# A change to a kernel

A Trainium2 kernel in raw Bass. Each change is traced through the code before it is run; then its result is given, and at the end why.

## The inputs

From the reference program:

~~~python
D_MODEL = 1024
BATCH = 1
SEQ = 256
DEPTH = 1
D_RNN = D_MODEL
N_LRU_BLOCKS = 16
LRU_BLOCK = D_RNN // N_LRU_BLOCKS
CONV_WIDTH = 4
LRU_C = 8.0
N_HEADS = 16
HEAD_DIM = 64
N_KV_GROUPS = 4
HEADS_PER_GROUP = N_HEADS // N_KV_GROUPS
D_ATTN = N_HEADS * HEAD_DIM
D_KV = N_KV_GROUPS * HEAD_DIM
CMP_LEN = 32
CMP_STRIDE = 16
CMP_HIDDEN = 256
SEL_LEN = 64
SEL_TOPK = 16
WINDOW = 512
Q_BLOCK = 64
FORCE_SCORE = 1e4
R_SEL = SEL_LEN // CMP_STRIDE
R_CMP = CMP_LEN // CMP_STRIDE
ALIBI_MAX_BIAS = 8.0
D_FF = 2816
D_PLE = 256
NORM_EPS = 1e-6
_IN_SIZES = (D_RNN, D_RNN, D_ATTN, D_KV, D_KV, D_KV, D_KV, D_KV, D_KV, 3 * N_HEADS, D_MODEL, D_MODEL)
D_IN = sum(_IN_SIZES)
IN_SPLITS = tuple(int(c) for c in np.cumsum(_IN_SIZES)[:-1])
DEPTH_2 = 2
N_A_LAYERS = DEPTH_2 // 2
N_B_LAYERS = DEPTH_2 - N_A_LAYERS
DN_ALPHA = (2.0 * DEPTH_2) ** 0.25
DN_BETA = (8.0 * DEPTH_2) ** -0.25
LN_EPS = 1e-5
HEAD_NORM_EPS = 1e-6
MIX_WIDTH = D_MODEL
MEM_LEN = 256
MEM_HEADS = 4
def setup_inputs(seed=0):
    out = dict(first_inputs(seed))
    for name, value in second_inputs(seed + 1).items():
        if name != "x":
            out[name + "_2"] = value
    return out
def setup_inputs(seed=0):
    import zlib
    import numpy as np
    out = dict(_drawn_inputs(seed))
    spreads = {}
    factors = {'lru_ba': 8.0,
     'lru_bx': 6.978,
     'cmp_pos_k': 24.531,
     'cmp_pos_v': 4.184,
     'ple_b_gate': 8.0,
     'a_b_gate_2': 8.0,
     'a_norm_g_2': 20.153}
    for name, (base, spread) in spreads.items():
        noise = np.random.default_rng([zlib.crc32(name.encode()), seed]).standard_normal(out[name].shape)
        drawn = base * np.exp(spread * noise) if base else spread * noise
        out[name] = jnp.asarray(drawn.astype(out[name].dtype))
    for name, factor in factors.items():
        out[name] = (out[name] * factor).astype(out[name].dtype)
    return out
~~~

## The kernel

This version passes the check below. Parts that the changes do not touch are left out, as marked.

~~~python
from contextlib import ExitStack
import numpy as np
import concourse.bass as bass
from concourse import mybir
# ... lines 5 to 11 stand in the diff
P = 128
D = 1024
S = 256
NT = S // P
NK = D // P
SLOT = 1024
RING = 8
PAIR = 2
NEG = -1e30
HEADS, HD, GROUPS = 16, 64, 4
NCMP = 15
# ... lines 23 to 25 left out
GH, GDK, GDV = 4, 96, 192
# ... lines 27 to 41 left out
SPLITS = 4
# ... lines 43 to 78 left out
def add(table, slot, name, *what):
    table.setdefault(slot, []).append((name, what))
# ... lines 81 to 117 left out
def act_steps():
# ... lines 119 to 124 left out
    for slot, (part, l, t, h) in routing_parts():
        if part == "pairs":
            add(steps, slot + 1, "gate_exp", l, t, h, TH)
# ... lines 128 to 166 left out
    for slot, (part, l, t, h) in routing_parts():
# ... lines 168 to 263 left out
    state.update(bank=0, of=4)
    plan_steps(pipelined(len(MEM_UNITS)), "mem", "0", 2)
    plan("gla_r", 4, "act", [4, 5, 6, 7])
    state.update(bank=0, of=8)
# ... lines 268 to 278 left out
    state.update(bank=0, of=2)
# ... lines 280 to 319 left out
    before, last = [], {}
# ... lines 321 to 354 left out
def weight_slots(a):
    w_in = a["w_in"][0]
    cuts = dict(xr=(0, 1024), gr=(1024, 2048), q=(2048, 3072), kc=(3072, 3328), vc=(3328, 3584),
                ks=(3584, 3840), vs=(3840, 4096), kw=(4096, 4352), vw=(4352, 4608), g=(4608, 4656),
# ... lines 359 to 402 left out
    w = w.reshape(-1, PAIR, P, SLOT).transpose(0, 2, 1, 3).reshape(-1, P, PAIR * SLOT)
    return w, ffn_slot
def constant_columns(a):
    i = np.arange(P)[:, None]
    cols = {}
    def put(name, x):
# ... lines 409 to 411 left out
        cols[name] = full
# ... lines 413 to 417 left out
    put("g_ffn", col(a["norm_ffn_pre"][0]))
# ... lines 419 to 442 left out
    return cols
# ... lines 444 to 454 left out
def build(nc, x_in, memT_in, weights, consts, where, rows_in, peer_uv, out):
    ids, drains, banks, before, freed_count = job_plan()
# ... lines 457 to 460 left out
    with ctx:
# ... lines 462 to 464 left out
        def sem(name):
            if name not in named:
                named[name] = ctx.enter_context(nc.semaphore(name))
            return named[name]
        ring = sb("weight_ring", [P, RING, SLOT])
# ... lines 470 to 472 left out
        xT = sb("xT", [P, NK, S])
# ... lines 474 to 476 left out
        with ExitStack() as inner:
# ... lines 478 to 480 left out
            x_split_r = place("x_split", NK * 2 * S)
            w_split_r = place("w_split", SPLITS * 2 * SLOT)
            act_split_r = place("act_split", 3 * 2 * S)
        arena = sb("arena", [P, ARENA])
        ps = [ctx.enter_context(nc.psum_tensor(f"bank{b}", [P, 512], F32)) for b in range(8)]
        def c(name, *dims):
            lo, hi = where[name]
            v = cst[:, lo:hi]
            if len(dims) == 2:
                v = v.rearrange("p (a b) -> p a b", a=dims[0])
            if len(dims) == 3:
                v = v.rearrange("p (a b c) -> p a b c", a=dims[0], b=dims[1])
            return v
        def area(lo, *dims):
            n = int(np.prod(dims))
            assert lo + n <= ARENA, (lo, dims)
            v = arena[:, lo:lo + n]
            if len(dims) == 2:
                v = v.rearrange("p (a b) -> p a b", a=dims[0])
            if len(dims) == 3:
                v = v.rearrange("p (a b c) -> p a b c", a=dims[0], b=dims[1])
            if len(dims) == 4:
                v = v.rearrange("p (a b c d) -> p a b c d", a=dims[0], b=dims[1], c=dims[2])
            return v
# ... lines 505 to 530 left out
        stat = area(small + 1102, 128)
        lam_t = area(small + 1230, 10, NK)
        att_nm = area(small + 1310, 3, 2)
        att_sum = area(small + 1316, 3, 2)
        att_rec = area(small + 1322, 3, 2)
        cmp_st = area(small + 1328, NT, 4, HEADS)
        mem_nm, mem_sum, mem_rec = (area(small + 1328 + 6 * n, 3, 2) for n in range(3))
        assert small + 1328 + 128 <= ARENA
        gate_s = [area(256 * b, S) for b in range(2)]
        act_T = area(512, S)
        up_s = [area(1280 + 256 * b, S) for b in range(2)]
# ... lines 542 to 548 stand in the diff
        gf = area(2048, GH * S)
        ge = area(3072, GH * S)
        gb = area(4096, GH * S)
        geb = area(5120, GH * S)
        gt = area(6144, GH * S)
        gkt = area(7168, GH, S)
        gke = area(8192, GH, S)
        scan_mask = area(9216, GH * S)
        kendT = area(10240, NT, GH, GDK)
        attnT = area(11008, NT, GH, CH)
# ... lines 559 to 592 left out
        tile_xT = xT[:, 0:4, :].rearrange("p k s -> p (k s)").rearrange("p (k s) -> p k s", k=NK)
        tile_mixT = xT[:, 4:8, :].rearrange("p k s -> p (k s)").rearrange("p (k s) -> p k s", k=NK)
# ... lines 595 to 600 left out
        def wait_filled(e, key):
            e.wait_ge(sem("psum_filled"), ids[key] + 1)
        def wait_drained(e, key):
            n = ids[key]
            e.wait_ge(sem("drained_by_" + drains[n]), freed_count[n])
        def bank(key):
            return ps[banks[ids[key]]]
        def counter(e):
            count, pending = {}, {}
            def done(ins, name, n=1):
                ins.then_inc(sem(name), n)
                count[name] = count.get(name, 0) + n
                pending[name] = count[name]
                return ins
            def settle():
                for name, v in pending.items():
                    e.wait_ge(sem(name), v)
                pending.clear()
            return done, settle, count
# ... lines 620 to 631 left out
        FFN_SLOT = where["ffn_slot"]
# ... lines 633 to 636 left out
        def _(pe):
            def next_weights():
                n = wt["n"]
                pe.wait_ge(sem(f"weights_loaded{n % RING // PAIR}"), 16 * (n // RING + 1))
# ... lines 641 to 643 left out
                return ring[:, n % RING, :]
            def held_weights(i):
                n = wt["n"] + i
                pe.wait_ge(sem(f"weights_loaded{n % RING // PAIR}"), 16 * (n // RING + 1))
                return ring[:, n % RING, :]
# ... lines 649 to 651 left out
            def mm(o, lhsT, rhs, start, stop, end=False, turn=False):
# ... lines 653 to 655 left out
                elif wt["owed"]:
                    wt["owed"] -= 1
                    ins.then_inc(sem("weight_free"), 1)
# ... lines 659 to 673 left out
            def token_rows(stage_name, lhs, nk, n, parts, tiles=NT):
                bs = [begin((stage_name, i)) for i in range(tiles * len(parts))]
                per = max(1, SLOT // n)
# ... lines 677 to 684 left out
            def turn_tokens(stage_name, src, ready, count):
                for i in range(4):
# ... lines 687 to 690 left out
                    for n in range(4):
                        k = 4 * (i % 2) + n
                        mm(b[:, n * P:(n + 1) * P], src[:, t, k * P:(k + 1) * P], ident, True, True, end=n == 3, turn=True)
            half = [(0, 512), (512, 512)]
            pe.sem_inc(sem("weight_free"), RING)
# ... lines 696 to 698 left out
            columns("xr", NK, xT)
            for n in "kv":
                columns(n + "c", 2, xT)
            columns("k_sel", 2, xT)
            columns("k_win", 2, xT)
# ... lines 704 to 712 left out
            token_rows("v_sw", xT, NK, 512, [(0, 512)])
            w = next_weights()
            b = begin(("nsa_gate", 0))
            for t in range(NT):
                for k in range(NK):
                    mm(b[:, t * 48:(t + 1) * 48], xT[:, k, t * P:(t + 1) * P], w[:, k * 48:(k + 1) * 48],
                       k == 0, k == NK - 1, end=(t == 1 and k == NK - 1))
            for n in "kv":
                bs = [begin(("hid_" + n, h)) for h in range(2)]
                wait_drained(pe, (n + "c", 0))
                for lp in range(16):
                    if lp % 4 == 0:
                        w = next_weights()
                    src = cmp_in[n][lp // 8].rearrange("p g (c l) -> p g c l", l=8)
                    rhs = src[:, :, lp // 8:lp // 8 + NCMP, lp % 8]
# ... lines 728 to 731 left out
            columns("q", NK, xT)
# ... lines 733 to 753 left out
            columns("att_gate", 2 * NZ0, xT)
# ... lines 755 to 763 left out
            for kind, u in attention_order():
                b = begin(("att_" + kind, u))
                if kind == "gate":
                    for i in range(2):
                        w = next_weights()
                        for k in range(NK):
                            mm(b[:, i * S:(i + 1) * S], w[:, k * P:(k + 1) * P], xT[:, k, :], k == 0, k == NK - 1,
# ... lines 771 to 774 left out
                h64 = slice(s * HD, (s + 1) * HD)
# ... lines 776 to 803 left out
            wt["owed"] += 1
            turn_tokens("xT_ffn", xn, "xn_ready", [3, 4])
            first_slot = wt["n"]
            assert first_slot == FFN_SLOT
            down = [begin(("ffn_down", i)) for i in range(4)]
            def split_mm(o, lhsT, rhs, start, stop, end=False, used=False):
                ins = pe.matmul(o, lhsT, rhs, start=start, stop=stop)
                if end:
                    ins.then_inc(sem("psum_filled"), 1)
                elif used:
# ... lines 814 to 827 stand in the diff
                                 end=k == NK - 1)
                else:
                    pe.wait_ge(sem("act_split"), f + 1)
                    for t in range(NT):
                        for h in range(2):
                            for i, (a, v) in enumerate(((0, 0), (0, 1), (1, 0))):
                                split_mm(down[2 * t + h][:, :], act_split[f % 3][:, a, t * P:(t + 1) * P],
                                         w[:, v, h * 512:(h + 1) * 512], f == 0 and i == 0, f == NF - 1 and i == 2,
                                         end=f == NF - 1 and i == 2, used=i == 0 and t == 0 and h == 0)
            wt["n"] += len(ffn_order())
# ... lines 838 to 841 left out
            token_rows("ple_gate", xT, NK, D, half)
            token_rows("ple_proj", c("pT", 2, S), 2, D, half)
            for l in range(1):
                turn_tokens("xT_in0", x, "x_ready", [3, 4])
                wait_drained(pe, ("xT_in0", 3))
                columns("gla_q", GH, xT, GDK)
                columns("gla_k", GH, xT, GDK)
                b = begin(("gla_g1", 0))
                w = next_weights()
                for k in range(NK):
                    mm(b[0:16, 0:S], w[:, k * 16:(k + 1) * 16], xT[:, k, :], k == 0, k == NK - 1, end=k == NK - 1)
# ... lines 853 to 859 left out
                columns("qm0", 2, xT)
                parts = [(0, 384), (384, 384)]
                token_rows("gla_v", xT, NK, GH * GDV, parts)
# ... lines 863 to 877 left out
                for n in range(NCH - 1):
                    o = slice((n % 2) * CH, (n % 2 + 1) * CH)
# ... lines 880 to 885 left out
                def memory(kind, u):
                    m, t = MEM_UNITS[u]
                    if kind == "score":
                        for s in range(2):
                            b = begin(("mem_score0", 2 * u + s))
                            h64 = slice(s * HD, (s + 1) * HD)
# ... lines 892 to 899 left out
                    if kind == "value":
                        b = begin(("mem_value0", 2 * u))
                        wait_drained(pe, ("mem_turn0", 2 * u))
                        for s in range(2):
                            h64 = slice(s * HD, (s + 1) * HD)
# ... lines 905 to 911 left out
                for k in range(NK):
                    w = next_weights()
                    for t in range(NT):
                        for h, (lo, width) in enumerate(parts):
                            mm(bs[2 * t + h][:, 0:width], xT[:, k, t * P:(t + 1) * P], w[:, lo:lo + width], k == 0,
# ... lines 917 to 923 left out
                for t in range(NT):
                    for hp in range(2):
                        b = begin(("gla_o", 2 * t + hp))
                        for par in range(2):
                            n = 2 * t + par
                            o = slice(par * CH, (par + 1) * CH)
                            for i in range(2):
                                h = 2 * hp + i
                                vcol = slice(h * GDV, (h + 1) * GDV)
# ... lines 933 to 945 left out
            def out_tile(t, ks):
                for k in ks:
# ... lines 948 to 1155 left out
        def _(sp):
# ... lines 1157 to 1161 left out
            with sp.Fori(0, pairs // per) as i:
                for s in range(per):
                    sp.wait_ge(sem("weight_free"), i * RING + PAIR * (s + 1))
                    sp.dma_start(ring[:, PAIR * s:PAIR * (s + 1), :].rearrange("p a n -> p (a n)"),
                                 weights[bass.ds(i * per + s, 1), :, :].rearrange("a p n -> p (a n)"))\
                      .then_inc(sem(f"weights_loaded{s}"), 16)
            for n in range(pairs // per * per, pairs):
                s = n % per
                sp.wait_ge(sem("weight_free"), PAIR * (n + 1))
                sp.dma_start(ring[:, PAIR * s:PAIR * (s + 1), :].rearrange("p a n -> p (a n)"),
                             weights[n:n + 1, :, :].rearrange("a p n -> p (a n)")).then_inc(sem(f"weights_loaded{s}"), 16)
# ... lines 1173 to 1177 left out
        def _(act):
            done, settle, count = counter(act)
# ... lines 1180 to 1184 left out
            def two(src):
                return src.rearrange("p (a s) -> p a s", a=2)
            def root(o, i, scale, eps, name):
                settle()
                done(act.activation(o, i, ACT.Sqrt, bias=c("eps")[:, eps:eps + 1], scale=scale), name)
# ... lines 1190 to 1207 left out
            def drain_mem_k(l):
                drain((f"mem_k{l}", 0), [(mem_k[:, l, :, :], two(bank((f"mem_k{l}", 0))[:, :]), ACT.Copy, {})])
            def drain_mem_v(l):
                for mt in range(2):
                    key = (f"mem_v{l}", mt)
                    drain(key, [(mem_v[:, l, mt, :], bank(key)[:, 0:256], ACT.Copy, {})])
# ... lines 1214 to 1216 left out
            def turned_tile(stage_name):
                for i in range(2):
                    key = (stage_name, i)
                    drain(key, [(tile_xT[:, 4 * i:4 * i + 4, :], bank(key)[:, :].rearrange("p (a s) -> p a s", a=4),
                                 ACT.Copy, {})])
            def drain_gate(n):
                dst, f = [(gma, ACT.Sigmoid if n < NZ0 else ACT.Copy), (gr, ACT.Copy), (gmr, ACT.Copy)][n // 4]
                i = n % 4
                drain(("att_gate", n), [(dst[:, 2 * i:2 * i + 2, :], two(bank(("att_gate", n))[:, :]), f, {})])
                if n in (3, 7, 11):
                    settle()
                    v = dst[:, 2 * NZ0 if n == 3 else 0:, :].rearrange("p k s -> p (k s)")
                    done(act.activation(v, v, ACT.Gelu_apprx_tanh if n == 7 else ACT.Sigmoid), "gates_shaped")
            def turned(stage_name):
                for i in range(4):
                    key = (stage_name, i)
                    drain(key, [(xT[:, 4 * (i % 2):4 * (i % 2) + 4, (i // 2) * P:(i // 2 + 1) * P],
                                 bank(key)[:, :].rearrange("p (a s) -> p a s", a=4), ACT.Copy, {})])
            rms_of_x(True)
            act.wait_ge(sem("lam_abs"), 1)
            done(act.activation(lam_t[:, 1, :], lam_t[:, 0, :], ACT.Exp, scale=-1.0), "lam_exp")
            act.wait_ge(sem("lam_w"), 1)
            done(act.activation(lam_t[:, 3, :], lam_t[:, 2, :], ACT.Ln), "lam_ln")
            for i in range(4):
                act.wait_ge(sem("pad_zeroed"), 1)
                drain(("xr", i), [(xr_pad[:, 2 * i:2 * i + 2, 3:], two(bank(("xr", i))[:, :]), ACT.Copy, {})])
            for n, br in (("k_sel", 0), ("k_win", 1)):
                drain((n, 0), [(kT[br][:, :, :], two(bank((n, 0))[:, :]), ACT.Copy, {})])
# ... lines 1245 to 1250 left out
            settle()
            for j in range(NK):
                done(act.activation(lru_t[:, j, :], lru_a[:, j, :], ACT.Tanh, scale=lam_t[:, 8, j:j + 1]), "lru_tanh")
            settle()
            for j in range(NK):
                done(act.activation(lru_a[:, j, :], lru_a[:, j, :], ACT.Exp, scale=lam_t[:, 9, j:j + 1]), "lru_exp")
            for t in range(NT):
                drain(("v_sw", t), [(v_sw[:, t, :], bank(("v_sw", t))[:, :], ACT.Copy, {})])
# ... lines 1259 to 1261 left out
            done(act.activation(lru_t.rearrange("p a s -> p (a s)"), lru_t.rearrange("p a s -> p (a s)"), ACT.Sqrt,
                                scale=2.0), "lru_root")
# ... lines 1264 to 1267 left out
            for i in range(4):
                drain(("q", i), [(qT[:, 2 * i:2 * i + 2, :], two(bank(("q", i))[:, :]), ACT.Copy,
                                  dict(scale=HD ** -0.5))])
# ... lines 1271 to 1276 left out
            for i in range(8):
# ... lines 1278 to 1280 left out
                drain(key, [(cmp_PT[0:NCMP, q4 * 4:q4 * 4 + 4, t * P:(t + 1) * P],
                             bank(key)[0:NCMP, :].rearrange("p (a s) -> p a s", a=4), ACT.Copy, {})])
            for kind, u in attention_order():
# ... lines 1284 to 1291 left out
                if kind == "turn":
                    n = 2 * (UNITS[u][2] + 1)
                    drain(key, [(att_PT[u % 2][:, 0:n, :], b[:, 0:n * P].rearrange("p (a s) -> p a s", a=n), ACT.Copy,
                                 {})])
            squares_of_product("mix_out")
            for t in range(NT):
                act.wait_ge(sem("post_sum"), t + 1)
                root(stat[:, 16 + t:17 + t], stat[:, 12 + t:13 + t], 1.0 / D, 0, "post_rms")
            for t in range(NT):
                act.wait_ge(sem("x_mixed"), t + 1)
                done(act.activation(xn[:, t, :], x[:, t, :], ACT.Square, accum_out=stat[:, t:t + 1]), "act_step")
                root(stat[:, 2 + t:3 + t], stat[:, t:t + 1], 1.0 / D, 0, "rms_ready")
# ... lines 1304 to 1313 stand in the diff
                if kind == "down":
                    continue
                wait_filled(act, ("ffn_" + kind, f))
                if f >= 2:
                    act.wait_ge(sem("act_split"), f - 1)
                dst = gate_s if kind == "gate" else up_s
                done(act.activation(dst[f % 2], bank(("ffn_" + kind, f))[:, S:2 * S], ACT.Copy), "ffn_low")
                if kind == "up":
                    wait_drained(act, ("ffn_gate", f))
                    done(act.activation(gate_s[f % 2], gate_s[f % 2], ACT.Silu), "ffn_silu")
# ... lines 1324 to 1328 left out
            turned("xT_ple")
# ... lines 1330 to 1334 left out
            turned("xT_in0")
            for name, dst, scale in (("gla_q", gq, GDK ** -0.5), ("gla_k", gk, 1.0)):
                for i in range(2):
                    drain((name, i), [(dst[0:GDK, 2 * i:2 * i + 2, :], two(bank((name, i))[0:GDK, :]), ACT.Copy,
                                       dict(scale=scale))])
            drain(("gla_g1", 0), [(g1T[0:16, :], bank(("gla_g1", 0))[0:16, 0:S], ACT.Copy, {})])
            act.wait_ge(sem("gla_abs"), 1)
            done(act.activation(ge[0:GDK], ge[0:GDK], ACT.Exp, scale=-1.0), "act_step")
            settle()
            done(act.activation(ge[0:GDK], ge[0:GDK], ACT.Ln, bias=c("eps")[0:GDK, 2:3]), "gla_softplus")
            drain(("qm0", 0), [(qmT[:, :, :], two(bank(("qm0", 0))[:, :]), ACT.Copy, dict(scale=HD ** -0.5))])
            act.wait_ge(sem("gla_cumsum"), 1)
            done(act.activation(geb[0:GDK], gb[0:GDK], ACT.Exp), "gla_exp")
            done(act.activation(gf[0:GDK], gb[0:GDK], ACT.Exp, scale=-1.0), "gla_exp")
            act.wait_ge(sem("gla_tail"), 1)
            done(act.activation(gt[0:GDK], gt[0:GDK], ACT.Exp), "gla_exp")
            for i in range(4):
                t, h = i // 2, i % 2
                drain(("gla_v", i), [(gv[:, t, h * 384:(h + 1) * 384], bank(("gla_v", i))[:, 0:384], ACT.Copy, {})])
            for kind, u in pipelined(len(MEM_UNITS)):
# ... lines 1355 to 1359 left out
                if kind == "turn":
                    drain(key, [(mem_PT[u % 2][:, :, :], bank(key)[:, :].rearrange("p (a s) -> p a s", a=4),
                                 ACT.Copy, {})])
# ... lines 1363 to 1365 left out
            for i in range(4):
                wait_filled(act, ("gla_o", i))
                for h in range(2):
# ... lines 1369 to 1371 left out
                    settle()
                if i % 2:
                    root(stat[:, 32 + 2 * i - 2:36 + 2 * i - 2], stat[:, 20 + 2 * i - 2:24 + 2 * i - 2], 1.0 / GDV, 0, "gla_rms")
            for t in range(NT):
                for i, n in enumerate((4, 2)):
                    key = (f"gla_mixT_{t}", i)
                    drain(key, [(mixT[:, 4 * i:4 * i + n, t * P:(t + 1) * P],
                                 bank(key)[:, 0:n * P].rearrange("p (a s) -> p a s", a=n), ACT.Copy, {})])
            def turned_peer_tile(t):
                for i in range(2):
                    key = (f"xT_peer0_{t}", i)
                    drain(key, [(xT[:, 4 * i:4 * i + 4, t * P:(t + 1) * P],
                                 bank(key)[:, :].rearrange("p (a s) -> p a s", a=4), ACT.Copy, {})])
            def head_tile(h, t):
                key = (f"peer_q0_{h}_{t}", 0)
                drain(key, [(pq[h][:, :, t * P:(t + 1) * P], bank(key)[:, 0:2 * P].rearrange("p (a s) -> p a s", a=2),
                             ACT.Copy, {})])
            def head_tile_keys(h, t):
                key = (f"peer_s0_{h}_{t}", 0)
                drain(key, [(sc[t][:, 2 * h:2 * h + 2, :], bank(key)[:, 0:2 * P].rearrange("p (a s) -> p a s", a=2),
                             ACT.Copy, {})])
            def head(h):
                key = (f"peer_q0_{h}", 0)
                drain(key, [(pq[h % 2], two(bank(key)[:, :]), ACT.Copy, {})])
            def head_keys(h):
                key = (f"peer_s0_{h}", 0)
                drain(key, [(sc[t][:, 2 * h:2 * h + 2, :],
                             bank(key)[:, t * 2 * P:(t + 1) * 2 * P].rearrange("p (a s) -> p a s", a=2),
                             ACT.Copy, {}) for t in range(NT)])
# ... lines 1401 to 1404 left out
            def gate_diagonal(n):
# ... lines 1406 to 1411 left out
                done(act.activation(gate_diag[n % 2], ident, ACT.Copy, scale=w[:, s:s + 1]), "gate_diag")
            def weighted(n):
# ... lines 1414 to 1422 left out
                done(act.activation(diag[n % DIAGS], gate_diag[n % 2], ACT.Copy, scale=hdot[:, s:s + 1]), "diag_ready")
            def blocks(key, dst, n, width=P, **kw):
                drain(key, [(dst, bank(key)[:, 0:n * width].rearrange("p (a s) -> p a s", a=n), ACT.Copy, kw)])
# ... lines 1426 to 1439 left out
            for n in range(SLOTS + 2 * LATER):
                for name, what in ACT_STEPS.get(n, []):
# ... lines 1442 to 1465 left out
                    if name == "dil_v":
                        o, = what
                        for h in range(2):
                            key = (f"dil_v_{o}", h)
                            size = S if h else 512
                            drain(key, [(dv[:, o, h * 512:h * 512 + size], bank(key)[:, 0:size], ACT.Copy, {})])
# ... lines 1472 to 1531 left out
        def _(dve):
            done, settle, count = counter(dve)
            def step(ins, name="dve_step"):
                done(ins, name)
                settle()
# ... lines 1537 to 1539 left out
            def turned(stage_name, gain):
                for i in range(4):
                    key = (stage_name, i)
                    wait_filled(dve, key)
                    ks = slice(4 * (i % 2), 4 * (i % 2) + 4)
                    done(dve.tensor_tensor(xT[:, ks, (i // 2) * P:(i // 2 + 1) * P],
                                           bank(key)[:, :].rearrange("p (a s) -> p a s", a=4),
                                           c(gain)[:, ks].unsqueeze(2).to_broadcast([P, 4, P]), ALU.mult),
                         "drained_by_dve")
# ... lines 1549 to 1553 left out
            def post_norm(stage_name, first, g, name):
# ... lines 1555 to 1559 left out
                for t in range(NT):
                    dve.wait_ge(sem("post_rms"), first + t + 1)
                    step(dve.reciprocal(stat[:, 18 + t:19 + t], stat[:, 16 + t:17 + t]))
                    for h in range(2):
                        key = (stage_name, 2 * t + h)
                        cols = slice(h * 512, (h + 1) * 512)
                        step(dve.scalar_tensor_tensor(tmp_tok[:, t, cols], bank(key)[:, :], stat[:, 18 + t:19 + t],
                                                      gain[:, cols], ALU.mult, ALU.mult), "drained_by_dve")
# ... lines 1568 to 1621 left out
            def experts(l, t, h, size):
# ... lines 1623 to 1636 left out
                high, low = sel_a[:, 0:size], sel_b[:, 0:size]
# ... lines 1638 to 1652 left out
            def add_to_x(stage_name, t):
                for h in range(2):
                    key = (stage_name, h)
                    wait_filled(dve, key)
                    cols = slice(h * 512, (h + 1) * 512)
                    done(dve.scalar_tensor_tensor(x[:, t, cols], x[:, t, cols], ALPHA, bank(key)[:, :], ALU.mult,
                                                  ALU.add), "drained_by_dve")
                settle()
                statistics(t)
            def dil_soft(o, u):
# ... lines 1663 to 1665 left out
                for part in range(o + 1):
# ... lines 1667 to 1669 left out
                    done(dve.scalar_tensor_tensor(
                        E[:, lo:lo + n, :], bank(key)[:, 0:n * nk].rearrange("p (g k) -> p g k", g=n),
                        P ** -0.5, mask[:, lo:lo + n, :], ALU.mult, ALU.add), "drained_by_dve")
# ... lines 1673 to 1679 left out
            def mem_soft(o, m):
                for s in range(2):
                    key = (f"mem_score1_{o}_{m}_{s}", 0)
                    wait_filled(dve, key)
                    done(dve.tensor_copy(mem1_E[m][:, s, :], bank(key)[:, 0:S]), "drained_by_dve")
# ... lines 1685 to 1693 left out
            def mixed(key, k):
                wait_filled(dve, key)
                done(dve.tensor_copy(tile_mixT[:, k, :], bank(key)[:, 0:P]), "drained_by_dve")
# ... lines 1697 to 1715 left out
            turned("xT_mix", "g_mix")
            wait_drained(dve, ("xr", 3))
            cw = c("conv_w", 4, NK)
            for k in range(4):
                for j in range(NK):
                    src = xr_pad[:, j, k:k + S]
                    if k == 0:
                        done(dve.tensor_scalar(xc[:, j, :], src, cw[:, k, j:j + 1], c("conv_b")[:, j:j + 1],
                                               ALU.mult, ALU.add), "dve_step")
                    else:
                        done(dve.scalar_tensor_tensor(xc[:, j, :], src, cw[:, k, j:j + 1], xc[:, j, :], ALU.mult,
                                                      ALU.add), "dve_step")
                settle()
            dve.sem_inc(sem("conv_done"), 1)
            dve.wait_ge(sem("consts_loaded"), 16)
            for n in "kv":
                key = (n + "c", 0)
                wait_filled(dve, key)
                for g in range(GROUPS):
                    for par in range(2):
                        ch = slice(par * HD, (par + 1) * HD)
                        src = bank(key)[(g % 2) * HD:(g % 2 + 1) * HD, (g // 2) * S + par:(g // 2 + 1) * S:2]\
                            .rearrange("p (c l) -> p c l", l=8)
                        for h in range(2):
                            pos = c("pos_" + n)[ch, h * 8:(h + 1) * 8].unsqueeze(1).to_broadcast([HD, 16, 8])
                            last = g == GROUPS - 1 and par == 1 and h == 1
                            done(dve.tensor_tensor(cmp_in[n][h][ch, g, :].rearrange("p (c l) -> p c l", l=8), src,
                                                   pos, ALU.add), "drained_by_dve" if last else "dve_step")
                settle()
# ... lines 1745 to 1754 left out
            for j in range(NK):
                done(dve.tensor_tensor_scan(xc[:, j, :], lru_a[:, j, :], lru_i[:, j, :], 0.0, ALU.mult, ALU.add),
                     "dve_step")
            settle()
            dve.sem_inc(sem("lru_scanned"), 1)
            wait_filled(dve, ("k_cmp", 0))
            step(dve.tensor_copy(k_cmp[:, :, :].rearrange("p m c -> p (m c)"), bank(("k_cmp", 0))[:, 0:2 * NCMP]),
                 "drained_by_dve")
            wait_filled(dve, ("v_cmp", 0))
            step(dve.tensor_copy(v_cmp[0:NCMP, :], bank(("v_cmp", 0))[0:NCMP, 0:256]), "drained_by_dve")
# ... lines 1765 to 1768 left out
            for t in range(NT):
                s, st = cmp_s[:, t], cmp_st[:, t]
                for h in range(2):
                    key = ("cmp_score", 2 * t + h)
                    wait_filled(dve, key)
                    done(dve.tensor_tensor(s.rearrange("p (j h) c -> p h j c", h=2)[:, h],
                                           bank(key)[:, 0:NK * NCMP].rearrange("p (j c) -> p j c", j=NK),
                                           bias[:, t * NK:(t + 1) * NK, h, :], ALU.add), "drained_by_dve")
                settle()
                step(dve.tensor_reduce(st[:, 0, :], s, AX, ALU.max))
                step(dve.tensor_tensor(s, s, st[:, 0, :].unsqueeze(2).to_broadcast(full), ALU.subtract), "cmp_shifted")
# ... lines 1780 to 1797 left out
            def add_recurrence(u):
                if u == 28:
                    settle()
                    dve.wait_ge(sem("recurrence_gated"), NK)
                    step(dve.tensor_tensor(yT[:, 0:4, :], yT[:, 0:4, :], xc[:, 0:4, :], ALU.add))
                if u == 29:
                    settle()
                    step(dve.tensor_tensor(yT[:, 4:7, :], yT[:, 4:7, :], xc[:, 4:7, :], ALU.add))
                if u == len(UNITS) - 1:
                    settle()
                    step(dve.tensor_tensor(yT[:, 7, :], yT[:, 7, :], xc[:, 7, :], ALU.add), "y_ready")
            nd = c("neg_dist")
            for kind, u in attention_order():
# ... lines 1811 to 1814 left out
                if kind == "score":
# ... lines 1816 to 1819 left out
                    step(dve.scalar_tensor_tensor(E, bias, SLOPES[2 * j + s],
                                                  bank(key)[:, 0:2 * nk].rearrange("p (b k) -> p b k", b=2),
                                                  ALU.mult, ALU.add), "drained_by_dve")
# ... lines 1823 to 1827 left out
                if kind == "value":
                    wait_filled(dve, key)
                    if j // 2 < NZ0:
                        wait_drained(dve, ("att_gate", j // 2))
                    else:
                        dve.wait_ge(sem("gates_shaped"), 1)
                    h64 = slice(s * HD, (s + 1) * HD)
                    cols = slice(t * P, (t + 1) * P)
                    done(dve.tensor_tensor(yT[h64, j, cols], bank(key)[h64, 0:P], gma[h64, j, cols], ALU.mult),
                         "drained_by_dve")
                    add_recurrence(u)
            post_norm("mix_out", 0, 0, "x_mixed")
# ... lines 1840 to 1872 stand in the diff
                if n + 3 < len(order):
                    split_slot(n + 3)
                if kind in ("gate", "up"):
                    key = ("ffn_" + kind, f)
                    total = (gate_s if kind == "gate" else up_s)[f % 2]
                    dve.wait_ge(sem("ffn_low"), 2 * f + (kind == "up") + 1)
                    done(dve.tensor_tensor(total, total, bank(key)[:, 0:S], ALU.add), "drained_by_dve")
# ... lines 1880 to 1887 stand in the diff
                t, cols = i // 2, slice((i % 2) * 512, (i % 2 + 1) * 512)
                wait_filled(dve, ("ple_gate", i))
                done(dve.tensor_tensor(tmp_tok[:, t, cols], bank(("ple_gate", i))[:, :], bias[:, cols], ALU.add),
                     "drained_by_dve")
                settle()
                dve.sem_inc(sem("ple_biased"), 1)
            dve.sem_inc(sem("rows_used"), 1)
            for i in range(4):
                t, cols = i // 2, slice((i % 2) * 512, (i % 2 + 1) * 512)
                wait_filled(dve, ("ple_proj", i))
                dve.wait_ge(sem("ple_sigmoid"), i + 1)
                step(dve.tensor_tensor(tmp_tok[:, t, cols], bank(("ple_proj", i))[:, :], tmp_tok[:, t, cols],
                                       ALU.mult), "drained_by_dve")
                step(dve.tensor_tensor(x[:, t, cols], x[:, t, cols], tmp_tok[:, t, cols], ALU.add),
                     "x_ready" if i % 2 else "dve_step")
            K = slice(0, GDK)
            for pair in range(2):
                key = ("gla_gate", pair)
                wait_filled(dve, key)
                for i in range(2):
                    h = 2 * pair + i
                    done(dve.tensor_scalar(gf[K, h * S:(h + 1) * S], bank(key)[K, i * S:(i + 1) * S],
                                           c("gla_b")[K, h:h + 1], None, ALU.add),
                         "drained_by_dve" if i else "dve_step")
            settle()
# ... lines 1913 to 1918 left out
            step(dve.tensor_tensor(gf[K], gf[K], ge[K], ALU.subtract))
# ... lines 1920 to 1922 left out
            step(dve.tensor_tensor(gt.rearrange("p (n c) -> p n c", c=CH)[K],
                                   b3[K, :, CH - 1:CH].to_broadcast([GDK, GH * NCH, CH]), b3[K], ALU.subtract),
# ... lines 1925 to 1928 left out
            done(dve.tensor_tensor(q2[K], q2[K], geb[K], ALU.mult), "dve_step")
            done(dve.tensor_tensor(kt2[K], k2[K], gf[K], ALU.mult), "dve_step")
            done(dve.tensor_tensor(ke2[K], k2[K], gt[K], ALU.mult), "dve_step")
            settle()
            dve.sem_inc(sem("gla_decayed"), 1)
            for t in range(NT):
                key = ("gla_kendT", t)
                wait_filled(dve, key)
                done(dve.tensor_copy(kendT[:, t].rearrange("p h k -> p (h k)"), bank(key)[:, 0:GH * GDK]),
                     "drained_by_dve")
            wait_filled(dve, ("gla_intra", 0))
            done(dve.tensor_tensor(attnT.rearrange("p t h c -> p (t h) c"),
                                   bank(("gla_intra", 0))[:, :].rearrange("p (a c) -> p a c", c=CH),
                                   c("tri").unsqueeze(1).to_broadcast([P, 8, CH]), ALU.mult), "drained_by_dve")
            dec = geb.rearrange("p (h n c) -> p h n c", h=GH, n=NCH)
            for n in range(NCH - 1):
                for hp in range(2):
                    key = ("gla_kv", 2 * n + hp)
                    wait_filled(dve, key)
                    for i in range(2):
                        h = 2 * hp + i
                        cols = slice(h * GDV, (h + 1) * GDV)
                        src = bank(key)[K, i * GDV:(i + 1) * GDV]
                        name = "drained_by_dve" if i else "dve_step"
                        if n == 0:
                            done(dve.tensor_copy(state[K, 0, cols], src), name)
                        else:
                            done(dve.scalar_tensor_tensor(state[K, n, cols], state[K, n - 1, cols],
                                                          dec[K, h, n, CH - 1:CH], src, ALU.mult, ALU.add), name)
                settle()
                dve.sem_inc(sem("gla_state"), 1)
            def mem_normaliser(u):
# ... lines 1961 to 1963 left out
                for s in range(2):
                    done(dve.tensor_scalar(mem_diag[u % 3][:, s, :], ident, r[:, s:s + 1], None, ALU.mult),
                         "mem_diag" if s else "dve_step")
                    if s == 0:
                        settle()
            for kind, u in pipelined(len(MEM_UNITS)):
                m, t = MEM_UNITS[u]
                if kind == "score":
                    E = mem_E[u % 3]
                    for s in range(2):
                        key = ("mem_score0", 2 * u + s)
                        wait_filled(dve, key)
                        done(dve.tensor_copy(E[:, s, :], bank(key)[:, 0:S]), "drained_by_dve")
                    settle()
# ... lines 1978 to 1982 left out
                if kind == "value":
                    key = ("mem_value0", 2 * u)
                    wait_filled(dve, key)
                    done(dve.tensor_copy(mixT[:, 6 + m, t * P:(t + 1) * P], bank(key)[:, 0:P]), "drained_by_dve")
            gain = row(3)
            wait_drained(dve, ("gla_r", 3))
            for t in range(NT):
                done(dve.tensor_tensor(grs[:, t, :], grs[:, t, :], gain[:, 0:768], ALU.mult), "dve_step")
            settle()
            dve.sem_inc(sem("rows_used"), 1)
            for i in range(4):
# ... lines 1994 to 1997 left out
                for h in range(2):
                    cols = slice((2 * hp + h) * GDV, (2 * hp + h + 1) * GDV)
                    done(dve.scalar_tensor_tensor(mixin[:, t, cols], bank(("gla_o", i))[:, h * GDV:(h + 1) * GDV],
                                                  stat[:, 32 + 2 * i + h:33 + 2 * i + h], grs[:, t, cols], ALU.mult,
                                                  ALU.mult), "drained_by_dve" if h else "dve_step")
                if hp:
                    settle()
# ... lines 2005 to 2047 left out
def prepare(inputs):
    a = {k: np.asarray(v) for k, v in inputs.items()}
    cols = constant_columns(a)
# ... lines 2051 to 2076 left out
~~~

## The check

Each version is built for the chip and then run in the instruction-level simulator with its race detector on. The run must end, and the outputs must be finite and agree with the reference within bounds. A version can fail by a data race, a semaphore race, a deadlock, NaN or inf, wrong values, a read of memory that it has not written, or a refusal by the build. The simulator fills memory that was never written with NaN and refuses most reads of bytes that still belong to an earlier tile. The race detector takes semaphore waits and drains, with what follows from them, as order. Queue order serves between TensorE's matmuls and transposes, except in the row-tile case below; on another engine it does not order a compute instruction's write after an earlier compute instruction's read, whatever the distance. It also counts as data races, when nothing orders them, two engines on one PSUM bank and 32-partition quadrant, reads included; two matmuls from different row tiles of one tiling mode into one bank and quadrant; and two Pool instructions in which different Q7 cores both read or both write the same 16 partitions, the cores being counted from each operand's start partition. A wait on an engine's compute instruction covers its earlier compute instructions. Most reads of SBUF or PSUM bytes last written under another tensor's name are refused, padding included.

## Change 1, to the kernel above

~~~diff
--- before.py
+++ after.py
@@ -5,7 +5,6 @@
 F32 = mybir.dt.float32
 U32 = mybir.dt.uint32
 F32R = mybir.dt.float32r
-HIGH = 0xFFFFF000
 ALU = mybir.AluOpType
 ACT = mybir.ActivationFunctionType
 AX = mybir.AxisListType.X
@@ -542,7 +541,6 @@
         x_split = x_split_r[:, :].rearrange("p (a b c) -> p a b c", a=NK, b=2)
         w_split = [w_split_r[:, 2 * SLOT * b:2 * SLOT * (b + 1)].rearrange("p (a b) -> p a b", a=2) for b in range(SPLITS)]
         act_split = [act_split_r[:, 2 * S * b:2 * S * (b + 1)].rearrange("p (a b) -> p a b", a=2) for b in range(3)]
-        masked = [area(17920 + SLOT * b, SLOT) for b in range(2)]
         tmp_tok = area(2048, NT, D)
         gq = area(0, GH, S)
         gk = area(1024, GH, S)
@@ -814,14 +812,13 @@
                     ins.then_inc(sem("split_used"), 1)
             for n, (kind, f) in enumerate(ffn_order()):
                 pe.wait_ge(sem("weight_free"), RING + first_slot + n + 1)
-                pe.wait_ge(sem("slot_high"), n + 1)
                 w = w_split[n % SPLITS]
                 if kind in ("gate", "up"):
                     b = begin(("ffn_" + kind, f))
                     for k in range(NK):
                         cols = slice(k * P, (k + 1) * P)
                         if n == 0 and k % 4 == 0:
-                            pe.wait_ge(sem("x_split"), k // 2 + 2)
+                            wait_drained(pe, ("xT_ffn", 2 + k // 4))
                         split_mm(b[:, :], w[:, 0, cols], x_split[:, k].rearrange("p a s -> p (a s)"), k == 0, False,
                                  used=k == 0 and n > 0)
                         split_mm(b[:, 0:S], w[:, 1, cols], x_split[:, k, 0, :], False, k == NK - 1,
@@ -1304,10 +1301,20 @@
             drain_mem_k(0)
             order = ffn_order()
             def slot_high(n):
-                act.wait_ge(sem("slot_masked"), n + 1)
-                done(act.activation(w_split[n % SPLITS][:, 0, :], masked[n % 2], ACT.Copy), "slot_high")
-            for n in range(3):
-                slot_high(n)
+                slot = FFN_SLOT + n
+                if n >= SPLITS:
+                    act.wait_ge(sem("split_used"), n - SPLITS + 1)
+                act.wait_ge(sem(f"weights_loaded{slot % RING // PAIR}"), 16 * (slot // RING + 1))
+                done(act.activation(w_split[n % SPLITS][:, 0, :], ring[:, slot % RING, :], ACT.Copy), "slot_high")
+            slot_high(0)
+            for i in range(4):
+                wait_filled(act, ("xT_ffn", i))
+                for k in range(4 * (i % 2), 4 * (i % 2) + 4):
+                    done(act.activation(x_split[:, k, 0, (i // 2) * P:(i // 2 + 1) * P],
+                                        bank(("xT_ffn", i))[:, k % 4 * P:(k % 4 + 1) * P], ACT.Copy,
+                                        scale=c("g_ffn")[:, k:k + 1]), "x_high")
+            slot_high(1)
+            slot_high(2)
             for n, (kind, f) in enumerate(order):
                 if n + 3 < len(order):
                     slot_high(n + 3)
@@ -1840,33 +1847,21 @@
             normalised_x(NT)
             order = ffn_order()
             first_slot = FFN_SLOT
-            def split(src, high, low, tmp, name):
-                step(dve.tensor_scalar(tmp.bitcast(U32), src.bitcast(U32), HIGH, None, ALU.bitwise_and))
-                done(dve.tensor_tensor(low, src, tmp, ALU.subtract), "dve_step")
-                step(dve.tensor_copy(high, tmp), name)
             def split_slot(n):
                 slot = first_slot + n
                 if n == 0:
                     dve.wait_ge(sem("weight_free"), RING + first_slot)
-                if n >= SPLITS:
-                    dve.wait_ge(sem("split_used"), n - SPLITS + 1)
-                dve.wait_ge(sem(f"weights_loaded{slot % RING // PAIR}"), 16 * (slot // RING + 1))
+                dve.wait_ge(sem("slot_high"), n + 1)
                 w = w_split[n % SPLITS]
-                if n >= 2:
-                    dve.wait_ge(sem("slot_high"), n - 1)
-                src, tmp = ring[:, slot % RING, :], masked[n % 2]
-                done(dve.tensor_scalar(tmp.bitcast(U32), src.bitcast(U32), HIGH, None, ALU.bitwise_and),
-                     "slot_masked")
-                settle()
-                done(dve.tensor_tensor(w[:, 1, :], src, tmp, ALU.subtract), "weight_free")
+                done(dve.tensor_tensor(w[:, 1, :], ring[:, slot % RING, :], w[:, 0, :], ALU.subtract), "weight_free")
             split_slot(0)
-            turned("xT_ffn", "g_ffn")
-            settle()
-            for kh in range(2):
-                for t in range(NT):
-                    ks, cols = slice(4 * kh, 4 * kh + 4), slice(t * P, (t + 1) * P)
-                    tmp = masked[1][:, 0:4 * P].rearrange("p (k s) -> p k s", k=4)
-                    split(xT[:, ks, cols], x_split[:, ks, 0, cols], x_split[:, ks, 1, cols], tmp, "x_split")
+            for i in range(4):
+                t, cols = i // 2, slice((i // 2) * P, (i // 2 + 1) * P)
+                dve.wait_ge(sem("x_high"), 4 * i + 4)
+                for k in range(4 * (i % 2), 4 * (i % 2) + 4):
+                    done(dve.scalar_tensor_tensor(x_split[:, k, 1, cols], bank(("xT_ffn", i))[:, k % 4 * P:(k % 4 + 1) * P],
+                                                  c("g_ffn")[:, k:k + 1], x_split[:, k, 0, cols], ALU.mult, ALU.subtract),
+                         "drained_by_dve" if k % 4 == 3 else "dve_step")
             split_slot(1)
             split_slot(2)
             for n, (kind, f) in enumerate(order):
@@ -1880,8 +1875,10 @@
                 if kind == "up":
                     settle()
                     dve.wait_ge(sem("ffn_silu"), f + 1)
-                    step(dve.tensor_tensor(act_T, gate_s[f % 2], up_s[f % 2], ALU.mult))
-                    split(act_T, act_split[f % 3][:, 0, :], act_split[f % 3][:, 1, :], up_s[f % 2], "act_split")
+                    done(dve.tensor_tensor(act_T, gate_s[f % 2], up_s[f % 2], ALU.mult), "dve_step")
+                    step(dve.tensor_tensor(act_split[f % 3][:, 0, :], gate_s[f % 2], up_s[f % 2], ALU.mult))
+                    step(dve.tensor_tensor(act_split[f % 3][:, 1, :], act_T, act_split[f % 3][:, 0, :], ALU.subtract),
+                         "act_split")
             post_norm("ffn_down", NT, 1, "x_ready")
             bias = row(2)
             for i in range(4):
~~~

### Trace

1. The diff, hunk by hunk.
 - Constant `HIGH` goes.
 - `masked` (arena 17920 to 19968) goes.
 - PE: the `slot_high` wait goes; the `x_split` wait becomes `wait_drained(pe, ("xT_ffn", 2 + k // 4))`.
 - ACT: `slot_high(n)` copies `ring[:, slot % RING, :]` into `w_split[n % SPLITS][:, 0, :]`, waiting `split_used` and `weights_loaded`. New: 16 scaled copies of the `xT_ffn` banks into `x_split[:, k, 0, ...]`, counted by `x_high`.
 - DVE: `split_slot` waits `slot_high` and subtracts; the low half of `x_split` comes straight from PSUM; `turned("xT_ffn", ...)` goes.
 - DVE: the activation product is formed twice, into `act_T` and into the high half, then subtracted.

2. Who still needs removed names? `HIGH`, `masked`, the helper `split` and the semaphores `x_split` and `slot_masked` appear only in removed lines among those printed. xT is no longer filled by `xT_ffn`. FFN matmuls read x_split, and `turned("xT_ple")` on ACT refills xT before `token_rows("ple_gate", xT, ...)`. Closed.

3. Weight slot 0. ACT waits `weights_loaded` for FFN_SLOT at `16 * (slot // RING + 1)`, the expression that DVE used. Can a later load overwrite the ring slot during ACT's read? The next load needs `weight_free`, which the DVE subtraction increments after `dve.wait_ge(sem("slot_high"), n + 1)`. The ACT read is therefore complete. DVE also sees the DMA data through ACT's wait. Closed.

4. Reuse of w_split. Slot 4 is written to buffer 0 by ACT at loop trip n=1, after `split_used` >= 1. PE's first matmul of slot 1 gives that increment. The Trainium skill's TensorE page says matmuls start and complete in program order, so slot 0's matmuls are over. Middle trip n=20: slot 23 waits for 20, which is slot 20's first matmul, so slot 19 in the same buffer (19 % 4 = 3 = 23 % 4) is done. DVE's write of `w[:, 1, :]` lost its own `split_used` wait, but it waits for `slot_high` n+1, which follows ACT's wait. The last three trips add no slot because of `n + 3 < len(order)`.

5. PE before slot n waits `weight_free` >= RING + first_slot + n + 1. `split_slot(0)` keeps `dve.wait_ge(sem("weight_free"), RING + first_slot)`, so all PE increments precede the DVE ones and the threshold names DVE's increment n+1. That instruction followed `slot_high` n+1, so the high half is covered without PE's dropped wait.
 - `settle` on `weight_free` uses DVE's small private count and passes early. Does any DVE access need it? The low half is only read by PE, which waits properly; DVE's rewrite at n+4 follows PE's use. Nothing depends on it.

6. x_split. i=0: bank columns n*P hold k = 0..3 of tile 0; ACT uses `k % 4 * P` and `(i // 2) * P`. i=3 gives k = 4..7 and tile 1. All 16 blocks are covered. `x_high` reaches 4, 8, 12, 16, matching `4 * i + 4`. DVE then reads the same bank, so ACT and DVE never meet in one bank. The drain increment sits at k % 4 == 3, one per key, the same four increments as in `turned`, so `freed_count` holds. PE at k=0 waits for job 2 (covering 0 and 1), at k=4 for job 3. Job 2 completes k 0..3 in both tiles. A drain wait also covers ACT's writes through `x_high`. Closed.

7. Operand legality. ACT and DVE may read PSUM; the DVE `scalar_tensor_tensor` has one PSUM tensor input, with the scalar pointer and x_split in SBUF. All start at partition 0. `scale=` as a [P,1] operand with Copy is already used for `gate_diag`. The gain constants are ordered by ACT's `early_consts_loaded` wait and DVE's later `rms_ready` wait on ACT. `ALU.mult, ALU.subtract` gives bank*g minus high, the right sign.

8. Earlier writes into the reused region. x_split, w_split and act_split were placed before `arena`, in an inner stack; 4096 + 8192 + 1536 = 13824 elements would end at 17920 if they start at 4096, just where `masked` began. The placement lines are left out. ACT now writes w_split[0] without waiting for DVE's `split_slot(0)`. Could attention data there still be in use? ACT waited `x_mixed` for both tiles. That follows all mix_out banks, hence all earlier PE work, earlier DVE work, and ACT work before `post_rms`. `drain_mem_k(0)` then waits for PE's memory keys. What else PE runs before `turn_tokens` is in omitted lines. Printed order covers the attention phase.
 - x_split's high half is now written while PE still turns xn for later i. If xn shared these bytes this would race; the location of xn is in omitted lines and nothing printed puts it there.

9. Activation split. `act_T` and the high half come from the same product; `step` settles both before the subtraction, and `act_split` is settled before the next f. act_split[f % 3] reuse: f=3 needs down 0 finished; DVE formerly had this by `split_used`, and now has the same value through `slot_high` n+4 from ACT. gate_s and up_s are held by `act.wait_ge(sem("act_split"), f - 1)`: at f=2 it asks for 1, meaning f=0 is done.

10. Deadlock? Slots 0..3 need at most `weight_free` FFN_SLOT + 5, below the FFN_SLOT + 8 available once PE has released its own slots. At trip n ACT needs PE's slot n started; slot n needs DVE's split from trip n-3, and a down slot needs an earlier up trip. DVE at trip n needs ACT's trip n copy. Every edge points backward or to the same trip in ACT, DVE order. ACT reaches the xT_ffn copies after slot 0 only, and PE fills those banks without the FFN splits. No cycle.

11. Values. The high half now relies on a write to the F32R split tensors rounding to the short form. If it kept all 32 bits, low would be zero and precision would drop. The Trainium skill does not say how an engine write to float32r rounds. In the old code the mask was kept separately in an fp32 buffer and copied to the split tensor, and low was written at once into it, which fits tensors whose writes round. With rounding to nearest, src minus high is exact in fp32 and low is at least as small as before. This fits the algebra: high is read back as stored.

12. Weighing. No race, cycle or count error is found. The riskiest new access is ACT's early write to w_split[0] and x_split; its cover is `act.wait_ge(sem("x_mixed"), t + 1)` and, for reuse, `act.wait_ge(sem("split_used"), n - SPLITS + 1)`. The remaining doubts are the rounding on write and the unseen placement of xn. The forecast is a pass.

Verdict before the run: it passes the check (chance of passing: 77 in 100).

### Result

The version passed the check. It also gave the right result on a Trainium2 chip.

## Why change 1 passed

A near version failed with a data race:

~~~text
PsumBankConflict: PSUM bank conflict (core 0): DVE READ(bank6) and the earlier Activation READ(bank6) both use PSUM bank 6, partitions 0-31, and nothing orders them: the earlier instruction is Activation instruction #193 and engine DVE is only synchronized with Activation instructions through #190.
Prior Instruction I-6494 : ACT Activation out=[dt.float32r@x_split_set+1536:[[4096, 128], [1, 128]]] in=[dt.float32@bank6_set+384:[[512, 128], [1, 128]], 0, dt.float32@const_tile_set+143:[[3910, 128], [1, 1]], 0] func=ActivationFunctionType.Copy  update:S[x_high]++1
[cut]
~~~

From that version to this one:

~~~diff
--- before.py
+++ after.py
@@ -1858,6 +1858,6 @@
             for i in range(4):
                 t, cols = i // 2, slice((i // 2) * P, (i // 2 + 1) * P)
+                dve.wait_ge(sem("x_high"), 4 * i + 4)
                 for k in range(4 * (i % 2), 4 * (i % 2) + 4):
-                    dve.wait_ge(sem("x_high"), 4 * i + k % 4 + 1)
                     done(dve.scalar_tensor_tensor(x_split[:, k, 1, cols], bank(("xT_ffn", i))[:, k % 4 * P:(k % 4 + 1) * P],
                                                   c("g_ffn")[:, k:k + 1], x_split[:, k, 0, cols], ALU.mult, ALU.subtract),
~~~

The tightest place is PSUM. ACT and DVE now both read each `xT_ffn` bank: ACT writes `x_split[:, k, 0, ...]` in four block copies, and DVE forms the low half from the same bank. `dve.wait_ge(sem("x_high"), 4 * i + 4)`, placed before the k loop, makes DVE wait for all four ACT reads of bank i (4, 8, 12, 16).

The near version waited inside the loop for `4 * i + k % 4 + 1`. That orders each `x_split` block but not the bank. Its message names ACT #193, writing `x_split_set+1536` from `bank6_set+384`. With 512 elements per k, this is k = 3, tile 0, so i = 0, the fourth copy. DVE was synchronized only through #190, the first copy. Its read likely was the k = 0 block, made after a wait for 1, while the copy at column 384 was still unordered. The columns differ, but the bank and partitions 0-31 are shared.

The deciding rule is in the check's text and the message: two engines in one bank and quadrant conflict, reads included. The Trainium skill's PSUM page says the same of the chip.

The weight half holds by `dve.wait_ge(sem("slot_high"), n + 1)` before the subtraction that increments `weight_free`, and by ACT's `split_used` wait.

The trace in hindsight. The forecast was right. Step 6 decided it: `x_high` of 4, 8, 12, 16 against `4 * i + 4`, hence "ACT and DVE never meet in one bank". Step 12 ranked the early writes to `w_split[0]` and `x_split` as riskiest; the near version broke at step 6's place instead.

Step 8 rested on omitted placement of `xn` and of the split tensors; the pass settles that door for the checker. Step 9 assumed the unseen `ffn_order` puts down 0 early enough, likewise settled by the pass. Step 11 rested on an inference about float32r writes; the right results in the simulator and on the chip support adequate rounding, though neither run shows the rounding rule itself.

To carry over. When a change makes ACT and DVE both read one PSUM bank in blocks, check that the second engine waits for the first engine's last access to that bank and quadrant, not merely for the block it consumes.
